# Rescheduling the mLSTM pair loop across the tensor, scalar and vector engines, with a per-head hx semaphore and a new fill table

A Trainium2 kernel in raw Bass, reviewed for correctness before it was run.

## The reference

~~~python
import jax, jax.numpy as jnp
from jax import lax
import numpy as np
D_MODEL = 1024
BATCH = 1
SEQ = 512
DEPTH = 2
DEC_BATCH = 1
DEC_SEQ = 64
PAST_LEN = 1024
CHUNK = 64
MIX = D_MODEL
A_HEADS = 8
A_KV_HEADS = 2
A_HEAD_DIM = (MIX // 2) // A_HEADS
WINDOW = 128
WINDOW_CHUNKS = WINDOW // CHUNK
ROPE_THETA = 500000.0
ROPE_DIM = A_HEAD_DIM // 4
M_HEADS = 4
M_HEAD_DIM = (MIX // 2) // M_HEADS
D_FF = 4 * D_MODEL
NORM_EPS = 1e-6
NEG = -1e30
A_Q = A_HEADS * A_HEAD_DIM
A_KV = A_KV_HEADS * A_HEAD_DIM
M_W = M_HEADS * M_HEAD_DIM
IN_COLS = A_Q + 2 * A_KV + 4 * M_W + 2 * M_HEADS
kernel_name = 'hymba_mlstm_swa_sink_streaming_step'
def rmsnorm(x, g):
    xf = x.astype(jnp.float32)
    r = lax.rsqrt(jnp.mean(xf * xf, axis=-1, keepdims=True) + NORM_EPS)
    return (xf * r * g.astype(jnp.float32)).astype(x.dtype)
def partial_rotary(x, pos):
    half = ROPE_DIM // 2
    inv = ROPE_THETA ** (-(jnp.arange(half, dtype=jnp.float32) * 2.0 / ROPE_DIM))
    ang = pos[:, None] * inv[None, :]
    cos = jnp.cos(ang)[None, :, None, :]
    sin = jnp.sin(ang)[None, :, None, :]
    xf = x.astype(jnp.float32)
    x1 = xf[..., :half]
    x2 = xf[..., half:ROPE_DIM]
    out = jnp.concatenate([x1 * cos - x2 * sin, x2 * cos + x1 * sin, xf[..., ROPE_DIM:]], axis=-1)
    return out.astype(x.dtype)
def sink_attention(q, k, v, valid, sink):
    B, N, Lq, H, d = q.shape
    G = k.shape[3]
    R = H // G
    qf = q.astype(jnp.float32).reshape(B, N, Lq, G, R, d)
    s = jnp.einsum('bnqgrd,bnkgd->bngrqk', qf, k.astype(jnp.float32)) * (d ** -0.5)
    s = jnp.where(valid[None, :, None, None, None, :], s, NEG)
    sk = sink.astype(jnp.float32).reshape(1, 1, G, R, 1, 1)
    mx = jnp.maximum(jnp.max(s, axis=-1, keepdims=True), sk)
    p = jnp.exp(s - mx)
    p = p / (jnp.sum(p, axis=-1, keepdims=True) + jnp.exp(sk - mx))
    o = jnp.einsum('bngrqk,bnkgd->bnqgrd', p, v.astype(jnp.float32))
    return o.reshape(B, N, Lq, H * d)
def banded_prompt_attention(q, k, v, sink):
    B, T, H, d = q.shape
    NC = T // CHUNK
    P = WINDOW_CHUNKS * CHUNK
    pad = ((0, 0), (P, 0), (0, 0), (0, 0))
    kc = jnp.pad(k, pad).reshape(B, NC + WINDOW_CHUNKS, CHUNK, A_KV_HEADS, d)
    vc = jnp.pad(v, pad).reshape(B, NC + WINDOW_CHUNKS, CHUNK, A_KV_HEADS, d)
    kb = jnp.concatenate([kc[:, j:j + NC] for j in range(WINDOW_CHUNKS + 1)], axis=2)
    vb = jnp.concatenate([vc[:, j:j + NC] for j in range(WINDOW_CHUNKS + 1)], axis=2)
    key_pos = (jnp.arange(NC)[:, None] - WINDOW_CHUNKS) * CHUNK + jnp.arange((WINDOW_CHUNKS + 1) * CHUNK)[None, :]
    valid = key_pos >= 0
    o = sink_attention(q.reshape(B, NC, CHUNK, H, d), kb, vb, valid, sink)
    return o.reshape(B, T, H * d)
def sample_attention(q, k_new, v_new, k_cache, v_cache, sink):
    B, S, H, d = q.shape
    kk = jnp.concatenate([k_cache.astype(k_new.dtype), k_new], axis=1)[:, None]
    vv = jnp.concatenate([v_cache.astype(v_new.dtype), v_new], axis=1)[:, None]
    valid = jnp.ones((1, kk.shape[2]), dtype=bool)
    o = sink_attention(q[:, None], kk, vv, valid, sink)
    return o.reshape(B, S, H * d)
def mlstm_chunkwise(q, k, v, ig, lf, C0, n0, m0, L):
    B, T, H, d = q.shape
    NC = T // L
    def blk(a):
        return a.astype(jnp.float32).reshape(B, NC, L, H, d).transpose(1, 0, 3, 2, 4)
    def gblk(a):
        return a.astype(jnp.float32).reshape(B, NC, L, H).transpose(1, 0, 3, 2)
    causal = jnp.tril(jnp.ones((L, L), dtype=bool))
    def step(carry, xs):
        C, n, m = carry
        qc, kc, vc, ic, fc = xs
        b = jnp.cumsum(fc, axis=-1)
        D = b[..., :, None] - b[..., None, :] + ic[..., None, :]
        D = jnp.where(causal, D, NEG)
        inter = b + m[..., None]
        mt = jnp.maximum(inter, jnp.max(D, axis=-1))
        S = jnp.einsum('bhtd,bhsd->bhts', qc, kc) * jnp.exp(D - mt[..., None])
        w_inter = jnp.exp(inter - mt)
        num = jnp.einsum('bhts,bhsd->bhtd', S, vc) + w_inter[..., None] * jnp.einsum('bhvk,bhtk->bhtv', C, qc)
        den = jnp.sum(S, axis=-1) + w_inter * jnp.einsum('bhk,bhtk->bht', n, qc)
        h = num / jnp.maximum(jnp.abs(den), jnp.exp(-mt))[..., None]
        mL = mt[..., -1]
        ws = jnp.exp(b[..., -1:] - b + ic - mL[..., None])
        decay = jnp.exp(b[..., -1] + m - mL)
        C_new = decay[..., None, None] * C + jnp.einsum('bhs,bhsv,bhsk->bhvk', ws, vc, kc)
        n_new = decay[..., None] * n + jnp.einsum('bhs,bhsk->bhk', ws, kc)
        return (C_new, n_new, mL), h
    carry0 = (C0.astype(jnp.float32), n0.astype(jnp.float32), m0.astype(jnp.float32))
    (C, n, m), hs = lax.scan(step, carry0, (blk(q), blk(k), blk(v), gblk(ig), gblk(lf)))
    h = hs.transpose(1, 0, 3, 2, 4).reshape(B, T, H, d)
    return h, C, n, m
def layer(x, pos, C0, n0, m0, k_cache, v_cache, chunk_len,
          g1, w_in, gate_b, sink, mnorm_g, w_out, g2, w_up, w_down):
    B, T, _ = x.shape
    h = rmsnorm(x, g1)
    z = h @ w_in
    sizes = [A_Q, A_KV, A_KV, M_W, M_W, M_W, M_W, M_HEADS]
    idx = [int(s) for s in np.cumsum(sizes)]
    aq, ak, av, mq, mk, mv, mo, mi, mf = jnp.split(z, idx, axis=-1)
    aq = partial_rotary(aq.reshape(B, T, A_HEADS, A_HEAD_DIM), pos)
    ak = partial_rotary(ak.reshape(B, T, A_KV_HEADS, A_HEAD_DIM), pos)
    av = av.reshape(B, T, A_KV_HEADS, A_HEAD_DIM)
    if k_cache is None:
        attn = banded_prompt_attention(aq, ak, av, sink)
        k_rows = ak[:, -WINDOW:]
        v_rows = av[:, -WINDOW:]
    else:
        attn = sample_attention(aq, ak, av, k_cache, v_cache, sink)
        k_rows = ak
        v_rows = av
    gb = gate_b.astype(jnp.float32)
    ig = mi.astype(jnp.float32) + gb[:M_HEADS]
    lf = jax.nn.log_sigmoid(mf.astype(jnp.float32) + gb[M_HEADS:])
    hm, C, n, m = mlstm_chunkwise(
        mq.reshape(B, T, M_HEADS, M_HEAD_DIM),
        mk.reshape(B, T, M_HEADS, M_HEAD_DIM) * (M_HEAD_DIM ** -0.5),
        mv.reshape(B, T, M_HEADS, M_HEAD_DIM),
        ig, lf, C0, n0, m0, chunk_len)
    hm = rmsnorm(hm, mnorm_g.reshape(M_HEADS, M_HEAD_DIM)).reshape(B, T, M_W)
    hm = hm * jax.nn.sigmoid(mo.astype(jnp.float32))
    mix = jnp.concatenate([attn.astype(x.dtype), hm.astype(x.dtype)], axis=-1)
    x = x + mix @ w_out
    u = rmsnorm(x, g2) @ w_up
    x = x + jnp.square(jax.nn.relu(u)) @ w_down
    return x, k_rows, v_rows, C, n, m
def setup_inputs(seed: int = 0) -> dict:
    key = jax.random.key(seed)
    ks = jax.random.split(key, 20)
    f32 = jnp.float32
    nrm = lambda k, s: jax.random.normal(k, s, dtype=f32)
    gate_b = jnp.concatenate([
        0.1 * nrm(ks[9], (DEPTH, M_HEADS)),
        jnp.linspace(3.0, 6.0, M_HEADS, dtype=f32)[None, :] + 0.1 * nrm(ks[10], (DEPTH, M_HEADS))], axis=-1)
    return {
        'x_prompt': nrm(ks[0], (BATCH, SEQ, D_MODEL)),
        'x_sample': nrm(ks[1], (DEC_BATCH, DEC_SEQ, D_MODEL)),
        'cache_k': nrm(ks[2], (DEPTH, DEC_BATCH, WINDOW, A_KV_HEADS, A_HEAD_DIM)),
        'cache_v': nrm(ks[3], (DEPTH, DEC_BATCH, WINDOW, A_KV_HEADS, A_HEAD_DIM)),
        'state_C': 0.1 * nrm(ks[4], (DEPTH, DEC_BATCH, M_HEADS, M_HEAD_DIM, M_HEAD_DIM)),
        'state_n': 0.1 * nrm(ks[5], (DEPTH, DEC_BATCH, M_HEADS, M_HEAD_DIM)),
        'state_m': 0.5 * nrm(ks[6], (DEPTH, DEC_BATCH, M_HEADS)),
        'norm1_g': 1.0 + 0.02 * nrm(ks[7], (DEPTH, D_MODEL)),
        'w_in': nrm(ks[8], (DEPTH, D_MODEL, IN_COLS)) * D_MODEL ** -0.5,
        'gate_b': gate_b,
        'attn_sink': 0.5 * nrm(ks[11], (DEPTH, A_HEADS)),
        'mnorm_g': 1.0 + 0.02 * nrm(ks[12], (DEPTH, M_W)),
        'w_out': nrm(ks[13], (DEPTH, MIX, D_MODEL)) * MIX ** -0.5,
        'norm2_g': 1.0 + 0.02 * nrm(ks[14], (DEPTH, D_MODEL)),
        'w_up': nrm(ks[15], (DEPTH, D_MODEL, D_FF)) * D_MODEL ** -0.5,
        'w_down': nrm(ks[16], (DEPTH, D_FF, D_MODEL)) * D_FF ** -0.5,
        'final_g': 1.0 + 0.02 * nrm(ks[17], (D_MODEL,)),
    }
def reference(x_prompt, x_sample, cache_k, cache_v, state_C, state_n, state_m,
              norm1_g, w_in, gate_b, attn_sink, mnorm_g, w_out, norm2_g, w_up, w_down, final_g):
    Bp, T, _ = x_prompt.shape
    Bs, S, _ = x_sample.shape
    pos_p = jnp.arange(T, dtype=jnp.float32)
    pos_s = jnp.arange(S, dtype=jnp.float32) + float(PAST_LEN)
    zC = jnp.zeros((Bp, M_HEADS, M_HEAD_DIM, M_HEAD_DIM), jnp.float32)
    zn = jnp.zeros((Bp, M_HEADS, M_HEAD_DIM), jnp.float32)
    zm = jnp.zeros((Bp, M_HEADS), jnp.float32)
    yp, ys = x_prompt, x_sample
    pk, pv, pC, pn, pm = [], [], [], [], []
    sk, sv, sC, sn, sm = [], [], [], [], []
    for l in range(DEPTH):
        w = (norm1_g[l], w_in[l], gate_b[l], attn_sink[l], mnorm_g[l], w_out[l], norm2_g[l], w_up[l], w_down[l])
        yp, k_r, v_r, C, n, m = layer(yp, pos_p, zC, zn, zm, None, None, CHUNK, *w)
        pk.append(k_r); pv.append(v_r); pC.append(C); pn.append(n); pm.append(m)
        ys, k_r, v_r, C, n, m = layer(ys, pos_s, state_C[l], state_n[l], state_m[l], cache_k[l], cache_v[l], S, *w)
        sk.append(k_r); sv.append(v_r); sC.append(C); sn.append(n); sm.append(m)
    y_prompt = rmsnorm(yp, final_g)
    y_sample = rmsnorm(ys, final_g)
    return (y_prompt, y_sample,
            jnp.stack(pk), jnp.stack(pv), jnp.stack(pC), jnp.stack(pn), jnp.stack(pm),
            jnp.stack(sk), jnp.stack(sv), jnp.stack(sC), jnp.stack(sn), jnp.stack(sm))
_drawn_inputs = setup_inputs
def setup_inputs(seed=0):
    import zlib
    import numpy as np
    out = dict(_drawn_inputs(seed))
    spreads = {}
    factors = {'attn_sink': 8.0, 'mnorm_g': 5.29, 'final_g': 8.245, 'norm2_g': 2.972}
    for name, (base, spread) in spreads.items():
        noise = np.random.default_rng([zlib.crc32(name.encode()), seed]).standard_normal(out[name].shape)
        drawn = base * np.exp(spread * noise) if base else spread * noise
        out[name] = __import__('jax').numpy.asarray(drawn.astype(out[name].dtype))
    for name, factor in factors.items():
        out[name] = (out[name] * factor).astype(out[name].dtype)
    return out
~~~

## The kernel before

This version passed the check below.

Parts that the change does not touch are left out, as marked.

~~~python
from contextlib import ExitStack
import concourse.bass as bass
from concourse import mybir
F32 = mybir.dt.float32
F32R = mybir.dt.float32r
ALU = mybir.AluOpType
ACT = mybir.ActivationFunctionType
AX = mybir.AxisListType
P = 128
DM = 1024
KT = DM // P
SEQ, DEC = 512, 64
T = SEQ + DEC
HALF = T // 2
DEPTH = 2
L = 64
NC = T // L
SAMPLE = NC - 1
NP = (NC + 1) // 2
WIN = 128
AH, AG, AD = 8, 2, 64
AJ = AH // AG
MH, MD = 4, 128
AQ, AKV, MW = AH * AD, AG * AD, MH * MD
COL_K, COL_V = AQ, AQ + AKV
COL_MQ = AQ + 2 * AKV
COL_MK, COL_MV, COL_MO = COL_MQ + MW, COL_MQ + 2 * MW, COL_MQ + 3 * MW
COL_GATE = COL_MQ + 4 * MW
GATE_AT = P - 2 * MH
FF = 4 * DM
GROUPS = FF // DM
EPS = 1e-6
A_SCALE = float(AD) ** -0.5
K_SCALE = float(MD) ** -0.5
ROPE_DIM = AD // 4
E_TOP, E_LOW = 1e30, 1e-36
PAST = 1024
S_GATE = 0
S_AK, S_AV = 1, 2
S_AQ = 3
S_MK, S_MQ, S_MO, S_MV = 7, 11, 15, 19
S_WOA, S_WOM = 23, 27
S_MLP = 31
SLOTS = S_MLP + GROUPS * KT
TILES = SLOTS + 8
PAIRS = (S_MLP + 1) // 2 + GROUPS * KT
UP = GROUPS * KT // 2
C_ID, C_ONE, C_COS, C_SIN = 0, 128, 256, 832
C_R = 1408
R_SEL, R_ROW, R_NEG, R_ID = 0, 1024, 1536, 2048
R_COLS = 2176
R_BLOCK = 64 + 4
# ... lines 53 to 69 left out
    for h in range(MH):
        for which, base in ((h, 0), (MH + h, 64)):
            r[base + h, R_SEL + which * P:R_SEL + (which + 1) * P] = 1.0
            r[base + 32 + h, R_SEL + which * P:R_SEL + (which + 1) * P] = 1.0
        r[h, R_ROW + h * P:R_ROW + (h + 1) * P] = 1.0
        r[32 + h, R_ROW + h * P:R_ROW + (h + 1) * P] = 1.0
        r[:, R_NEG + h * P:R_NEG + (h + 1) * P] = np.tril(np.full((P, P), -1e30, np.float32), -1)
    r[:, R_ID:R_ID + P] = np.eye(P)
    return c
S_FILL = 6
A_FILL = (9, 3, 1)
P_FILL = (2, 2)
M_FILL = (2, 2, 2)
M_LAST = (2, 1, 0)
def hymba_step(nc, inputs, outs):
    (x_prompt, x_sample, cache_k, cache_v, state_C, state_n, state_m, norm1_g, w_in, gate_b,
     attn_sink, mnorm_g, w_out, norm2_g, w_up, w_down, final_g, const) = inputs
    (y_prompt, y_sample, p_k, p_v, p_C, p_n, p_m, s_k, s_v, s_C, s_n, s_m) = outs
    with ExitStack() as ctx:
        def sem(name):
            return ctx.enter_context(nc.semaphore(name))
        base = (nc.sbuf_base + 63) // 64 * 64
        top = [base]
        def place(name, shape, dt=F32, where=None):
            size = 4
            for n in shape[1:]:
# ... lines 96 to 135 left out
        rconst = place("rconst", [P, R_COLS], F32R)
        ncr = place("ncr", [P, T], F32R)
        acl = place("acl", [P, T + L], F32R)
        last_sq = place("last_sq", [P, T], where=xl_off)
# ... lines 140 to 142 left out
        g9 = place("g9", [P, 6 * 16])
        gT = place("gT", [P, NP, 3, MH])
        gD = place("gD", [P, NP * MH])
        small = place("small", [P, 64])
        kout = place("kout", [P, 2, P])
        arena = top[0]
        vwin = place("vwin", [P, NC, P])
        kcT = place("kcT", [P, WIN])
        kraw = place("kraw", [P, WIN])
# ... lines 152 to 154 left out
        pT2 = place("pT2", [P, AJ * P], where=tmp_off + AJ * 2 * P * 4)
        end = top[0]
        top[0] = arena
        ktok = place("ktok", [P, MH, MD])
# ... lines 159 to 161 left out
        sw = place("sw", [P, MH, P], where=kT_off)
        hx = place("hx", [P, MH, MD + 1], where=xl_off)
        hs = place("hs", [P, MH, MD], where=xl_off + T * 4)
        top[0] = max(top[0], end)
        cout = place("cout", [P, 2, MH * MD], where=arena)
        s21 = place("s21", [P, 2, 4, P], where=arena)
# ... lines 168 to 178 left out
        h_sum, h_m2, h_rs, h_sq, h_den = (att_s[:, MH * i:MH * (i + 1)] for i in range(5))
        three = lambda bank, r: psum[0:r, bank, 0:3 * (MD + 1)].rearrange("p (h d) -> p h d", h=3)
        def gain(n, k):
            r = 2 * DEPTH if n == 2 * DEPTH else n // 2 + (DEPTH if n % 2 else 0)
            return gains[:, r * KT + k:r * KT + k + 1]
        psum = ctx.enter_context(nc.psum_tensor("psum", [P, 8, 512], F32))
# ... lines 185 to 224 left out
        s_ownc = sem("s_ownc")
        s_own, s_old, s_hx, s_sqh = sem("s_own"), sem("s_old"), sem("s_hx"), sem("s_sqh")
        s_hs, s_back = sem("s_hs"), sem("s_back")
        s_u, s_st = sem("s_u"), sem("s_st")
        s_s2, s_rs, s_hm, s_hmh, s_hmd = sem("s_s2"), sem("s_rs"), sem("s_hm"), sem("s_hmh"), sem("s_hmd")
# ... lines 230 to 232 left out
        s_lhalf, s_lx, s_xgh = sem("s_lhalf"), sem("s_lx"), sem("s_xgh")
        s_xg, s_yt, s_yed, s_yea = sem("s_xg"), sem("s_yt"), sem("s_yed"), sem("s_yea")
        s_kvo, s_mo, s_cno, s_yo = sem("s_kvo"), sem("s_mo"), sem("s_cno"), sem("s_yo")
        def tile_of(s):
            return s if s < S_WOA else (S_WOA + 2 * (s - S_WOA) if s < S_MLP else s + 8)
        def end_tile(g):
            return TILES * (g // SLOTS) + tile_of(g % SLOTS + 1)
        landed, got = {}, [0, 0]
        for n in range(PAIRS * DEPTH):
            got[n % 2] += 16 * {2: 4, 3: 4, 12: 2, 13: 2}.get(n % PAIRS, 1)
            landed[n] = got[n % 2]
        fills = {}
        def plan_fills(kind, first, end, steps, counts, at_last):
            u = first
            for c in range(steps):
                for i, n in enumerate(at_last if c == steps - 1 else counts):
                    fills[kind, c, i] = (u, min(u + n, end))
                    u = min(u + n, end)
            fills[kind, steps, 0] = (u, end)
        fills["s", 0, 0] = (8 * S_MK, 8 * S_MK + S_FILL)
        plan_fills("a", 8 * S_MK + S_FILL, 8 * S_WOA, NC, A_FILL, A_FILL)
        fills["p", 0, 0] = (8 * S_WOA, 8 * S_WOA + P_FILL[0])
        fills["p", 0, 1] = (8 * S_WOA + P_FILL[0], 8 * S_WOA + sum(P_FILL))
        plan_fills("m", 8 * S_WOA + sum(P_FILL), 8 * S_WOM, NP, M_FILL, M_LAST)
        def slots_done(kind, c, i):
            a, b = fills[kind, c, i]
            return range(-(-(a + 1) // 8) - 1, b // 8) if b > a else range(0)
        def tiles_done(kind, c, i):
            return [(u // 8, u % 8 // 4, u % 8 == 7) for u in range(*fills[kind, c, i])
                    if u % 8 == 7 or (u >= 8 * S_WOA and u % 8 == 3)]
        def gate_pieces(c, i):
            done = []
            for cc in range(NC):
                for ii in range(3):
                    ready = 4 * (min(max(fills["a", cc, ii][1] // 8, S_MO), S_MV) - S_MO)
                    now = range(len(done), min(ready, len(done) + 1))
# ... lines 269 to 273 left out
        def x_ready(n, k):
            if n == 0:
                return (s_x0a if k % 2 else s_x0), k // 2 + 1
            l, second = (n - 1) // 2, n % 2
            return s_evac, TILES * l + (S_WOA + 8 if second else TILES - 8) + k + 1
        def keys(c):
            return WIN + L if c >= 2 else (c + 1) * L
        def n_pt1(l, c):
            return (NC - 1) * l + max(c - 1, 0)
        def n_pt2(l, c):
            return (NC - 1) * l + (c if c < 2 else c - 1)
        def rows(p):
            return L if p == NP - 1 else P
        def pair_cols(p):
            return slice(p * P, p * P + rows(p))
        def old_state(p):
            return 2 if p == NP - 1 else (p - 1) % 2
# ... lines 291 to 407 left out
        def _(act):
# ... lines 409 to 413 left out
            A = nc.scalar.activation
# ... lines 415 to 484 left out
            for l in range(DEPTH):
# ... lines 486 to 519 left out
                act.dma_start(s_v[l, 0].rearrange("t g d -> t (g d)"), vwin[0:DEC, SAMPLE, :]).then_inc(s_kvo, 16)
                def fill(kind, c, i):
                    for s in slots_done(kind, c, i):
                        split(g0 + s + 2)
                        if S_MO <= s < S_MV:
                            act.wait_ge(s_evac, TILES * l + s + 1)
                            A(z[:, 12 + s - S_MO, :], z[:, 12 + s - S_MO, :], ACT.Exp, scale=-1.0).then_inc(s_moe, 1)
                fill("s", 0, 0)
                for c in range(NC):
                    a, nk = NC * l + c, keys(c)
                    act.wait_ge(s_neg, a + 1)
                    if c or l:
# ... lines 532 to 556 left out
                    fill("a", c, 2)
                ch = lambda b, p: psum[:, b, 0:MH * rows(p)].rearrange("p (h t) -> p h t", h=MH)
                tt = lambda buf, p: buf[:, 0:MH * rows(p)].rearrange("p (h t) -> p h t", h=MH)
                def scores_exp(p):
                    r = rows(p)
                    act.wait_ge(s_e, NP * l + p + 1)
                    A(eexp[0:r, :, 0:r], ch(5, p)[0:r], ACT.Exp).then_inc(s_ex, 1)
                def token_major(p, dst, arrived, done):
                    r = rows(p)
                    act.wait_ge(arrived, NP * l + p + 1)
                    A(dst[0:r, :, 0:MD], psum[0:r, 7, :].rearrange("p (h d) -> p h d", h=MH), ACT.Copy).then_inc(done, 1)
                def own_part(p):
                    r = rows(p)
                    act.wait_ge(s_own, NP * l + p + 1)
                    A(hx[0:r, 0:3], three(6, r), ACT.Copy).then_inc(s_ownc, 1)
                def head_squares(p):
                    r = rows(p)
                    act.wait_ge(s_hx, NP * l + p + 1)
                    for h in range(MH):
                        ins = A(hs[0:r, h, :], hx[0:r, h, 0:MD], ACT.Square, accum_out=h_sum[0:r, h:h + 1])
                    ins.then_inc(s_sqh, 1)
                def head_factor(p):
                    r = rows(p)
                    act.wait_ge(s_s2, NP * l + p + 1)
                    link(A(h_rs[0:r], h_m2[0:r], ACT.Ln))
                    link(A(h_rs[0:r], h_rs[0:r], ACT.Exp, scale=-0.5))
                    A(h_sq[0:r], h_rs[0:r], ACT.Square, scale=0.5 ** 0.5).then_inc(s_rs, 1)
                def finish(p):
                    act.wait_ge(s_hm, NP * l + p + 1)
                    A(hid_h[:, MH:2 * MH, pair_cols(p)], tt(tmp[2], p), ACT.Copy).then_inc(s_hmh, 1)
                act.wait_ge(s_kvo, 16 * 6 * (l + 1))
                scores_exp(0)
                token_major(0, ktok, s_tk, s_kev)
                fill("a", NC, 0)
                fill("p", 0, 0)
                token_major(0, vtok, s_tv, s_vev)
                fill("p", 0, 1)
                for p in range(NP):
                    if p:
                        own_part(p)
                        finish(p - 1)
                    fill("m", p, 0)
                    head_squares(p)
                    if p < NP - 1:
                        token_major(p + 1, vtok, s_tv, s_vev)
                    fill("m", p, 1)
                    head_factor(p)
                    if p < NP - 1:
                        scores_exp(p + 1)
                        token_major(p + 1, ktok, s_tk, s_kev)
                    fill("m", p, 2)
                fill("m", NP, 0)
                finish(NP - 1)
                act.wait_ge(s_co, 2 * (l + 1))
                for w, (co, no) in enumerate(((p_C, p_n), (s_C, s_n))):
                    act.dma_start(co[l, 0].rearrange("h v k -> v h k"),
                                  cout[:, w, :].rearrange("p (h k) -> p h k", h=MH)).then_inc(s_cno, 16)
                    act.dma_start(no[l, 0], kout[0:MH, w, :]).then_inc(s_cno, 16)
                slot_m, tile_m = g0 + S_MLP, TILES * l + S_MLP + 8
                bank_c = 2 * ((tile_m + 1) % 2)
                def up_hi_raw(g, pi):
# ... lines 618 to 675 left out
                def squares(k):
                    if k >= 3:
                        act.wait_ge(s_sa, 6 * l + k - 2)
                    A((ssum, rms, sqr)[0 if k == 0 else 1 + k % 2][:], x[:, k, :], ACT.Square).then_inc(s_sq, 1)
                def group(g, first=False, last=False):
                    if first:
                        first_pair()
# ... lines 683 to 808 left out
        def _(dve):
# ... lines 810 to 814 left out
            V = nc.vector
# ... lines 816 to 867 left out
            for k in range(1, 4):
                norm_tile(0, k)
            def add_squares(first, end):
                for k in range(first, end):
                    dve.wait_ge(s_sqa, k + 1)
# ... lines 873 to 902 left out
            for l in range(DEPTH):
# ... lines 904 to 983 left out
                def gates_score_rows():
                    V.tensor_scalar(ncr[0:MH, :], row(6), -1.0, None, ALU.mult)
                    link(V.tensor_copy(acl[0:MH, 0:T], row(3)))
                    V.scalar_tensor_tensor(ncr[32:32 + MH, :], row(6), -1.0, f(ncr[0:MH, :]), ALU.mult, ALU.subtract)
                    V.tensor_tensor(acl[32:32 + MH, 0:T], row(3), f(acl[0:MH, 0:T]), ALU.subtract)
                def gates_parts():
# ... lines 990 to 1008 left out
                V.tensor_copy(kcT[:], psum[:, 7, 3 * P:4 * P]).then_inc(s_setd, 1)
                def gate_of(c, i):
                    for h, n in gate_pieces(c, i):
                        zz = z[:, 12 + h, n * T // 4:(n + 1) * T // 4]
# ... lines 1013 to 1015 left out
                        V.tensor_scalar(zz, zz, gains[:, 40 + MH * l + h:41 + MH * l + h], None, ALU.mult).then_inc(s_moz, 1)
                def fill(kind, c, i, early=True, late=True):
                    for s, m, whole in tiles_done(kind, c, i):
                        if not early:
                            pass
                        elif s < S_WOA:
                            tile = s - S_MK + (4 if S_MO <= s < S_MV else -4 if s >= S_MV else 0)
                            plain(s, z[:, tile, :], K_SCALE if s < S_MQ else None)
                        else:
                            add_x(t0 + tile_of(s) + m, 2 * (s - S_WOA) + m)
                        if whole and late:
                            split(g0 + s + 2)
                fill("s", 0, 0)
                for c in range(NC):
                    a, nk = NC * l + c, keys(c)
                    dve.wait_ge(s_sc, a + 1)
                    for b in range(2):
# ... lines 1033 to 1045 left out
                    fill("a", c, 0)
                    gate_of(c, 0)
                    dve.wait_ge(s_T, a + 1)
                    if nk != WIN:
                        V.tensor_copy(pT2[:], psum[:, 7, :]).then_inc(s_pt2, 1)
                    fill("a", c, 1)
                    gate_of(c, 1)
                    if c < 5:
                        (gates_sums, gates_maxima, gates_exponents, gates_parts, gates_score_rows)[c]()
                    dve.wait_ge(s_aoh, a + 1)
                    cs = slice(c * L, (c + 1) * L)
                    V.tensor_tensor(hid_l[:, 0:AJ, cs], psum[:, 6, 0:AJ * L].rearrange("p (j q) -> p j q", j=AJ),
                                    f(hid_h[:, 0:AJ, cs]), ALU.subtract).then_inc(s_ao, 1)
                    if c == 4:
                        dve.wait_ge(s_gt, l + 1)
                        for q in range(3):
                            V.tensor_copy(gT[:, 0:NP - 1, q, :], psum[:, 7, 0:(NP - 1) * R_BLOCK].rearrange(
                                "p (n c) -> p n c", n=NP - 1)[:, :, 32 * q:32 * q + MH])
                            V.tensor_copy(gT[0:L, NP - 1, q, :],
                                          psum[0:L, 7, (NP - 1) * R_BLOCK + 32 * q:(NP - 1) * R_BLOCK + 32 * q + MH])
                        V.tensor_copy(gD[:], psum[:, 7, 384:384 + NP * MH]).then_inc(s_gtd, 1)
                    fill("a", c, 2)
                    gate_of(c, 2)
                ch = lambda b, p: psum[:, b, 0:MH * rows(p)].rearrange("p (h t) -> p h t", h=MH)
                tt = lambda buf, p: buf[:, 0:MH * rows(p)].rearrange("p (h t) -> p h t", h=MH)
                def weighted(p):
                    r = rows(p)
                    dve.wait_ge(s_swp, NP * l + p + 1)
                    dve.wait_ge(s_ex, NP * l + p + 1)
# ... lines 1075 to 1077 left out
                def new_state(p):
                    r = rows(p)
                    dve.wait_ge(s_own, NP * l + p + 1)
                    dve.wait_ge(s_u, NP * l + p + 1)
                    if p:
                        dve.wait_ge(s_st, NP * l + p)
                    V.tensor_copy(hx[0:r, 3], psum[0:r, 5, 0:MD + 1])
                    for h in range(MH):
                        new = psum[:, 4, h * (MD + 1):(h + 1) * (MD + 1)] if h < 3 else psum[:, 5, 2 * (MD + 1):3 * (MD + 1)]
                        if p == 0:
                            ins = V.tensor_copy(cst[:, 0, h], new)
                        else:
                            ins = V.scalar_tensor_tensor(cst[:, p % 2, h], cst[:, old_state(p), h],
                                                         gD[:, p * MH + h:p * MH + h + 1], new, ALU.mult, ALU.add)
                    ins.then_inc(s_st, 1)
                def heads(p):
                    r = rows(p)
                    if p == 0:
                        dve.wait_ge(s_own, NP * l + 1)
                        V.tensor_copy(hx[0:r, 0:3], three(6, r)).then_inc(s_hx, 1)
                    else:
                        dve.wait_ge(s_ownc, (NP - 1) * l + p)
                        dve.wait_ge(s_old, (NP - 1) * l + p)
                        for h in range(MH):
                            old = (psum[0:r, 7, h * (MD + 1):(h + 1) * (MD + 1)] if h < 3
                                   else psum[0:r, 5, MD + 1:2 * (MD + 1)])
                            ins = V.scalar_tensor_tensor(hx[0:r, h], old, gT[0:r, p, 1, h:h + 1], hx[0:r, h], ALU.mult, ALU.add)
                        ins.then_inc(s_hx, 1)
                def head_sums(p):
                    r = rows(p)
                    dve.wait_ge(s_hx, NP * l + p + 1)
                    den = hx[0:r, :, MD]
                    link(V.scalar_tensor_tensor(h_den[0:r], den, EPS, den, ALU.mult, ALU.mult))
                    link(V.tensor_tensor(h_den[0:r], h_den[0:r], gT[0:r, p, 2, :], ALU.max))
                    dve.wait_ge(s_sqh, NP * l + p + 1)
                    V.scalar_tensor_tensor(h_m2[0:r], h_sum[0:r], 1.0 / MD, h_den[0:r], ALU.mult, ALU.add).then_inc(s_s2, 1)
                def scaled(p):
                    r = rows(p)
                    dve.wait_ge(s_rs, NP * l + p + 1)
                    dve.wait_ge(s_s2, NP * l + p + 1)
                    link(V.scalar_tensor_tensor(h_sq[0:r], h_sq[0:r], -1.0, h_m2[0:r], ALU.mult, ALU.mult))
                    link(V.scalar_tensor_tensor(h_rs[0:r], h_sq[0:r], 1.5, h_rs[0:r], ALU.add, ALU.mult))
                    V.tensor_tensor(hs[0:r], hx[0:r, :, 0:MD],
                                    h_rs[0:r].rearrange("p (h o) -> p h o", o=1).to_broadcast([r, MH, MD]),
                                    ALU.mult).then_inc(s_hs, 1)
                def gated(p):
                    dve.wait_ge(s_back, NP * l + p + 1)
                    V.tensor_tensor(tt(tmp[2], p), ch(7, p), z[:, 12:16, pair_cols(p)], ALU.mult).then_inc(s_hm, 1)
                def low_part(p):
                    dve.wait_ge(s_hmh, NP * l + p + 1)
                    V.tensor_tensor(hid_l[:, MH:2 * MH, pair_cols(p)], tt(tmp[2], p), f(hid_h[:, MH:2 * MH, pair_cols(p)]),
                                    ALU.subtract).then_inc(s_hmd, 1)
                weighted(0)
                gate_of(NC, 0)
                fill("a", NC, 0)
                fill("p", 0, 0)
                fill("p", 0, 1)
                gate_of(NC, 1)
                for p in range(NP):
                    new_state(p)
                    if p:
                        gated(p - 1)
                    fill("m", p, 0)
                    heads(p)
                    if p:
                        low_part(p - 1)
                    head_sums(p)
                    fill("m", p, 1)
                    scaled(p)
                    if p < NP - 1:
                        weighted(p + 1)
                        fill("m", p, 2)
                fill("m", NP - 1, 2)
                fill("m", NP, 0, late=False)
                gated(NP - 1)
                for w in range(2):
                    dve.wait_ge(s_ct, 2 * (l + 1))
                    V.tensor_copy(cout[:, w, :], psum[:, 6 - w, :])
                    V.tensor_copy(kout[0:MH, w, :], psum[0:MH, 4, w * P:(w + 1) * P]).then_inc(s_co, 1)
                    if w == 0:
                        low_part(NP - 1)
                fill("m", NP, 0, early=False)
                tile_m, slot_m = t0 + S_MLP + 8, g0 + S_MLP
                hid0 = 8 * GROUPS * l
# ... lines 1162 to 1174 left out
                def up_lo_a22(u, pi):
                    dve.wait_ge(s_uh, 4 * u + 4)
                    V.tensor_tensor(w6_l[:], raw_of(pi)[:, 4:8, P:2 * P], f(w6_h[:]), ALU.subtract).then_inc(s_uw, 1)
                def up_sums(g, pi, v, swapped=False):
                    u, raw = UP * l + 4 * g + pi, raw_of(pi)
                    a11, a12, a21, a22 = (raw[:, 4 * j:4 * j + 4, i * P:(i + 1) * P] for i in range(2) for j in range(2))
# ... lines 1181 to 1215 left out
                def first_pair():
# ... lines 1217 to 1232 left out
                    sum_rounded(3, 5)
                def group(g, first=False, last=False):
                    if first:
                        first_pair()
# ... lines 1237 to 1328 left out
                dve.wait_ge(s_tf, 7 * l + 1)
                dve.wait_ge(s_evac, t0 + tile_of(S_WOM) + 6)
                second_sum(0)
                second_sum(1)
# ... lines 1333 to 1335 left out
                add_wom(6)
                dve.wait_ge(s_evac, t0 + tile_of(S_WOM) + 7)
                second_sum(2)
                sum_rounded(1, 2, 0, 2)
                norm_tile(n, 6)
                add_wom(7)
                dve.wait_ge(s_evac, t0 + tile_of(S_WOM) + 8)
                second_sum(3)
                norm_tile(n, 7)
# ... lines 1345 to 1383 left out
        def _(pe):
            M = nc.tensor.matmul
            TR = nc.tensor.transpose
# ... lines 1387 to 1402 left out
            def unit(l, u):
                s, e = u // 8, u % 8
                g = SLOTS * l + s
                if e == 0:
                    pe.wait_ge(s_lo, g + 1)
                    if s == S_WOA:
                        pe.wait_ge(s_ao, NC * (l + 1))
                if s < S_WOA:
                    t, k, first, last = TILES * l + s, e, e == 0, e == 7
# ... lines 1412 to 1427 left out
            def wom_first(l):
                g, t = SLOTS * l + S_WOM, TILES * l + tile_of(S_WOM)
                pe.wait_ge(s_lo, g + 1)
                for a in range(2):
                    pe.wait_ge(s_hmd, NP * (l + 1) if a else NP * l + -(-HALF // P))
                    for m in range(2):
# ... lines 1434 to 1440 left out
                        if a:
                            ins.then_inc(s_tile, 1)
            def fill(l, kind, c, i):
                for u in range(*fills[kind, c, i]):
                    unit(l, u)
# ... lines 1446 to 1472 left out
            for l in range(DEPTH):
                for u in range(8):
                    unit(l, u)
                    if l == 0 and u == 1:
# ... lines 1477 to 1481 left out
                        pe.wait_ge(s_x0a, 2)
                for u in range(8, 8 * S_MK):
                    if u == (8 if l else 12):
                        sum_squares(2 * l)
# ... lines 1486 to 1501 left out
                pe.wait_ge(s_rot, 5 * (l + 1))
                for c in range(NC):
                    a, nk = NC * l + c, keys(c)
                    for j in range(AJ):
                        for g in range(AG):
# ... lines 1507 to 1523 left out
                    if n_pt2(l, c):
                        pe.wait_ge(s_pt2, n_pt2(l, c))
                    old = nk // P * P
                    o4 = psum[:, 6, 0:AJ * L].rearrange("p (j q) -> p j q", j=AJ)
                    of_group = lambda probs, g: probs[:, g * AJ * L:(g + 1) * AJ * L].rearrange("p (j q) -> p j q", j=AJ)
                    for j in range(AJ):
                        if old:
                            ins = TR(psum[:, 6, j * P:(j + 1) * P], prob[:, j, 0:P], ident)
                        if nk != WIN:
                            ins = TR(psum[:, 7, j * P:(j + 1) * P], prob[:, j, old:old + P], ident)
                    ins.then_inc(s_T, 1)
                    fill(l, "a", c, 1)
                    if old:
                        pe.wait_ge(s_pt1, n_pt1(l, c) + 1)
                        older = vcache[:] if c == SAMPLE else vwin[:, max(c - 2, 0), :]
                        for g in range(AG):
                            ins = M(o4[g * AD:(g + 1) * AD], older[:, g * AD:(g + 1) * AD], of_group(pT1, g), start=True, stop=nk == WIN)
                    if nk != WIN:
                        pe.wait_ge(s_pt2, n_pt2(l, c) + 1)
                        for g in range(AG):
                            ins = M(o4[g * AD:(g + 1) * AD], vwin[:, c, g * AD:(g + 1) * AD], of_group(pT2, g), start=not old, stop=True)
                    ins.then_inc(s_pv, 1)
                    if c == 4:
                        pe.wait_ge(s_g4, l + 1)
                        pe.wait_ge(s_zclear, 1)
                        for p in range(NP):
                            r = L if p == NP - 1 else P
                            TR(psum[0:r, 7, p * R_BLOCK:(p + 1) * R_BLOCK], z[0:R_BLOCK, 13, p * P:p * P + r],
                               ident[0:R_BLOCK, 0:R_BLOCK])
                        M(psum[:, 7, 384:384 + NP * MH], ones[0:MH, :], g9[0:MH, 48:48 + NP * MH], start=True, stop=True).then_inc(s_gt, 1)
                    fill(l, "a", c, 2)
                sel = lambda i: rconst[:, R_SEL + i * P:R_SEL + (i + 1) * P]
                head = lambda p, h: slice(h * rows(p), (h + 1) * rows(p))
                wide = lambda at, p: rconst[:, at:at + MH * P].rearrange("p (h t) -> p h t", h=MH)[:, :, 0:rows(p)]
                def scores(p):
                    r, cs = rows(p), pair_cols(p)
                    e5 = psum[:, 5, 0:MH * r].rearrange("p (h t) -> p h t", h=MH)
                    if p:
                        pe.wait_ge(s_st, NP * l + p)
                    for h in range(MH):
                        ins = M(psum[0:r, 4, head(p, h)], z[:, h, cs], z[:, 4 + h, cs], start=True, stop=True)
                    ins.then_inc(s_swp, 1)
                    if p:
                        pe.wait_ge(s_hx, NP * l + p)
                    M(e5, rconst[:, R_ID:R_ID + P], wide(R_NEG, p), start=True, stop=False)
                    M(e5, acl[:, p * P:(p + 1) * P], wide(R_ROW, p), start=False, stop=False)
                    for h in range(MH):
                        ins = M(psum[:, 5, head(p, h)], sel(h), ncr[:, cs], start=False, stop=h == MH - 1)
                    ins.then_inc(s_e, 1)
                def token_major(p, tile, signal):
                    r = rows(p)
                    for h in range(MH):
                        ins = TR(psum[0:r, 7, h * MD:(h + 1) * MD], z[:, tile + h, pair_cols(p)], ident)
                    ins.then_inc(signal, 1)
                part = lambda r, bank, n: psum[0:r, bank, n * (MD + 1):(n + 1) * (MD + 1)]
                def own_keys(p):
                    a, r = NP * l + p, rows(p)
                    pe.wait_ge(s_sw, a + 1)
                    pe.wait_ge(s_vev, a + 1)
                    for h in range(MH):
                        ins = M(part(r, 6, h) if h < 3 else part(r, 5, 0), sw[0:r, h, 0:r], vtok[0:r, h], start=True, stop=True)
                    ins.then_inc(s_own, 1)
                def state_parts(p):
                    a, r = NP * l + p, rows(p)
                    pe.wait_ge(s_kev, a + 1)
                    pe.wait_ge(s_wv, a + 1)
# ... lines 1590 to 1592 left out
                def from_state(p):
                    a, r = NP * l + p, rows(p)
                    pe.wait_ge(s_hm, a)
                    pe.wait_ge(s_st, a)
                    for h in range(MH):
                        ins = M(part(r, 7, h) if h < 3 else part(r, 5, 1), z[:, 4 + h, pair_cols(p)], cst[:, old_state(p), h],
                                start=True, stop=True)
                    ins.then_inc(s_old, 1)
                def back(p):
                    r = rows(p)
                    pe.wait_ge(s_hs, NP * l + p + 1)
                    for h in range(MH):
                        ins = TR(psum[:, 7, head(p, h)], hs[0:r, h], ident[0:r, 0:r])
                    ins.then_inc(s_back, 1)
                pe.wait_ge(s_evac, TILES * l + S_MO)
                pe.wait_ge(s_rcon, 1)
                scores(0)
                token_major(0, 0, s_tk)
                fill(l, "a", NC, 0)
                fill(l, "p", 0, 0)
                pe.wait_ge(s_kev, NP * l + 1)
                pe.wait_ge(s_evac, TILES * l + S_WOA)
                token_major(0, 8, s_tv)
                fill(l, "p", 0, 1)
                pe.wait_ge(s_ao, NC * (l + 1))
                for p in range(NP):
                    a = NP * l + p
                    own_keys(p)
                    state_parts(p)
                    if p:
                        back(p - 1)
                    fill(l, "m", p, 0)
                    if p:
                        from_state(p)
                    fill(l, "m", p, 1)
                    if p < NP - 1:
                        pe.wait_ge(s_hx, a + 1)
                        token_major(p + 1, 8, s_tv)
                        scores(p + 1)
                        pe.wait_ge(s_vev, a + 2)
                        token_major(p + 1, 0, s_tk)
                    fill(l, "m", p, 2)
                fill(l, "m", NP, 0)
                pe.wait_ge(s_st, NP * (l + 1))
                pe.wait_ge(s_hx, NP * (l + 1))
                for w in range(2):
                    for h in range(MH):
                        TR(psum[:, 6 - w, h * P:(h + 1) * P], cst[:, 1 - w, h, 0:MD], ident)
                    TR(psum[0:MH, 4, w * P:(w + 1) * P], cst[:, 1 - w, :, MD], ident).then_inc(s_ct, 1)
                back(NP - 1)
                wom_first(l)
                for u in range(8 * S_WOM + 8, 8 * S_MLP):
                    unit(l, u)
                tile_m, slot_m, hid0 = TILES * l + S_MLP + 8, SLOTS * l + S_MLP, 8 * GROUPS * l
                bank_d, bank_c = 2 * (tile_m % 2), 2 * ((tile_m + 1) % 2)
                def up_pair(g, pi, first=False, swapped=False):
                    u = UP * l + 4 * g + pi
                    wa, wb = slot_m % 2, (slot_m + 1) % 2
# ... lines 1651 to 1656 left out
                    def product(bank, weights, moving, start):
                        for k in range(4):
                            (hi, lo), (mh, ml) = weights(k), moving(k)
                            out = psum[:, bank, 0:HALF]
                            M(out, hi, mh, start=start and k == 0, stop=False, skip_group_check=not start)
                            M(out, hi, ml, start=False, stop=False, skip_group_check=not start)
                            ins = M(out, lo, mh, start=False, stop=k == 3, skip_group_check=not start)
                        ins.then_inc(s_pr, 1)
                    a, c, d = 6 + pi % 2, bank_c + pi % 2, bank_d + pi % 2
# ... lines 1666 to 1676 left out
                    if first:
                        pe.wait_ge(s_tl, 5 * l + 2)
                    product(a, lambda k: s_21(k, 0), lambda k: sum_x(k, 1), False)
                    pe.wait_ge(s_fc, u + (2 if first else 1))
                    if pi < 2:
# ... lines 1682 to 1687 left out
                    if first:
                        pe.wait_ge(s_tl, 5 * l + 4)
                    product(a, lambda k: s_34(k, 0), lambda k: sum_x(k, 2), False)
                    pe.wait_ge(s_snap, 4 * u + 3)
                    product(c, lambda k: s_34(k, 1), lambda k: block_x(k, 1, 1), False)
                    pe.wait_ge(s_uw, 4 * u + 4)
                    pe.wait_ge(s_snap, 4 * u + 4)
                    if first:
                        pe.wait_ge(s_tl, 5 * l + 5)
                    product(a, lambda k: (w6_h[:, k], w6_l[:, k]), lambda k: sum_x(k, 3), False)
                def down_tile(g, i):
                    pe.wait_ge(s_lo, slot_m + 8 * g + i + 1)
# ... lines 1700 to 1797 left out
_INS = ["x_prompt", "x_sample", "cache_k", "cache_v", "state_C", "state_n", "state_m", "norm1_g", "w_in", "gate_b",
        "attn_sink", "mnorm_g", "w_out", "norm2_g", "w_up", "w_down", "final_g"]
_OUTS = [(1, SEQ, DM), (1, DEC, DM)] + [(DEPTH, 1, WIN, AG, AD)] * 2 + [
    (DEPTH, 1, MH, MD, MD), (DEPTH, 1, MH, MD), (DEPTH, 1, MH)] + [(DEPTH, 1, DEC, AG, AD)] * 2 + [
    (DEPTH, 1, MH, MD, MD), (DEPTH, 1, MH, MD), (DEPTH, 1, MH)]
def kernel(**inputs):
# ... lines 1804 to 1809 left out
    ins = [nc.dram_tensor(name, a.shape, F32, kind="ExternalInput").ap() for name, a in arrays.items()]
    outs = [nc.dram_tensor(f"out_{i}", shape, F32, kind="ExternalOutput").ap() for i, shape in enumerate(_OUTS)]
# ... lines 1812 to 1815 left out
~~~

## The change

The change shortens the chain from one mLSTM pair to the next. The score product for pair p+1 is split from its exponents and issued as soon as bank 4 is free, and the exponential and `weighted(p+1)` move ahead of the head normalisation of pair p. `s_hx` now counts heads instead of pairs, so the scalar engine can square a head as soon as that head is combined. `M_FILL` becomes a table with one row per pair, so the output-projection filler units fit the new gaps.

~~~diff
--- before.py
+++ after.py
@@ -78,10 +78,9 @@
     return c
 S_FILL = 6
 A_FILL = (9, 3, 1)
 P_FILL = (2, 2)
-M_FILL = (2, 2, 2)
-M_LAST = (2, 1, 0)
+M_FILL = ((2, 1, 2), (2, 2, 2), (2, 2, 2), (2, 2, 2), (2, 1, 0))
 def hymba_step(nc, inputs, outs):
     (x_prompt, x_sample, cache_k, cache_v, state_C, state_n, state_m, norm1_g, w_in, gate_b,
      attn_sink, mnorm_g, w_out, norm2_g, w_up, w_down, final_g, const) = inputs
     (y_prompt, y_sample, p_k, p_v, p_C, p_n, p_m, s_k, s_v, s_C, s_n, s_m) = outs
@@ -241,20 +240,20 @@
         for n in range(PAIRS * DEPTH):
             got[n % 2] += 16 * {2: 4, 3: 4, 12: 2, 13: 2}.get(n % PAIRS, 1)
             landed[n] = got[n % 2]
         fills = {}
-        def plan_fills(kind, first, end, steps, counts, at_last):
+        def plan_fills(kind, first, end, steps, counts):
             u = first
             for c in range(steps):
-                for i, n in enumerate(at_last if c == steps - 1 else counts):
+                for i, n in enumerate(counts[c]):
                     fills[kind, c, i] = (u, min(u + n, end))
                     u = min(u + n, end)
             fills[kind, steps, 0] = (u, end)
         fills["s", 0, 0] = (8 * S_MK, 8 * S_MK + S_FILL)
-        plan_fills("a", 8 * S_MK + S_FILL, 8 * S_WOA, NC, A_FILL, A_FILL)
+        plan_fills("a", 8 * S_MK + S_FILL, 8 * S_WOA, NC, [A_FILL] * NC)
         fills["p", 0, 0] = (8 * S_WOA, 8 * S_WOA + P_FILL[0])
         fills["p", 0, 1] = (8 * S_WOA + P_FILL[0], 8 * S_WOA + sum(P_FILL))
-        plan_fills("m", 8 * S_WOA + sum(P_FILL), 8 * S_WOM, NP, M_FILL, M_LAST)
+        plan_fills("m", 8 * S_WOA + sum(P_FILL), 8 * S_WOM, NP, M_FILL)
         def slots_done(kind, c, i):
             a, b = fills[kind, c, i]
             return range(-(-(a + 1) // 8) - 1, b // 8) if b > a else range(0)
         def tiles_done(kind, c, i):
@@ -567,13 +566,14 @@
                     A(dst[0:r, :, 0:MD], psum[0:r, 7, :].rearrange("p (h d) -> p h d", h=MH), ACT.Copy).then_inc(done, 1)
                 def own_part(p):
                     r = rows(p)
                     act.wait_ge(s_own, NP * l + p + 1)
+                    act.wait_ge(s_hs, NP * l + p)
                     A(hx[0:r, 0:3], three(6, r), ACT.Copy).then_inc(s_ownc, 1)
                 def head_squares(p):
                     r = rows(p)
-                    act.wait_ge(s_hx, NP * l + p + 1)
                     for h in range(MH):
+                        act.wait_ge(s_hx, MH * (NP * l + p) + h + 1)
                         ins = A(hs[0:r, h, :], hx[0:r, h, 0:MD], ACT.Square, accum_out=h_sum[0:r, h:h + 1])
                     ins.then_inc(s_sqh, 1)
                 def head_factor(p):
                     r = rows(p)
@@ -599,11 +599,12 @@
                     head_squares(p)
                     if p < NP - 1:
                         token_major(p + 1, vtok, s_tv, s_vev)
                     fill("m", p, 1)
+                    if p < NP - 1:
+                        scores_exp(p + 1)
                     head_factor(p)
                     if p < NP - 1:
-                        scores_exp(p + 1)
                         token_major(p + 1, ktok, s_tk, s_kev)
                     fill("m", p, 2)
                 fill("m", NP, 0)
                 finish(NP - 1)
@@ -1093,20 +1094,20 @@
                 def heads(p):
                     r = rows(p)
                     if p == 0:
                         dve.wait_ge(s_own, NP * l + 1)
-                        V.tensor_copy(hx[0:r, 0:3], three(6, r)).then_inc(s_hx, 1)
+                        V.tensor_copy(hx[0:r, 0:3], three(6, r)).then_inc(s_hx, MH)
                     else:
                         dve.wait_ge(s_ownc, (NP - 1) * l + p)
                         dve.wait_ge(s_old, (NP - 1) * l + p)
                         for h in range(MH):
                             old = (psum[0:r, 7, h * (MD + 1):(h + 1) * (MD + 1)] if h < 3
                                    else psum[0:r, 5, MD + 1:2 * (MD + 1)])
-                            ins = V.scalar_tensor_tensor(hx[0:r, h], old, gT[0:r, p, 1, h:h + 1], hx[0:r, h], ALU.mult, ALU.add)
-                        ins.then_inc(s_hx, 1)
+                            V.scalar_tensor_tensor(hx[0:r, h], old, gT[0:r, p, 1, h:h + 1], hx[0:r, h], ALU.mult,
+                                                   ALU.add).then_inc(s_hx, 1)
                 def head_sums(p):
                     r = rows(p)
-                    dve.wait_ge(s_hx, NP * l + p + 1)
+                    dve.wait_ge(s_hx, MH * (NP * l + p + 1))
                     den = hx[0:r, :, MD]
                     link(V.scalar_tensor_tensor(h_den[0:r], den, EPS, den, ALU.mult, ALU.mult))
                     link(V.tensor_tensor(h_den[0:r], h_den[0:r], gT[0:r, p, 2, :], ALU.max))
                     dve.wait_ge(s_sqh, NP * l + p + 1)
@@ -1131,22 +1132,24 @@
                 gate_of(NC, 0)
                 fill("a", NC, 0)
                 fill("p", 0, 0)
                 fill("p", 0, 1)
-                gate_of(NC, 1)
                 for p in range(NP):
                     new_state(p)
                     if p:
                         gated(p - 1)
-                    fill("m", p, 0)
                     heads(p)
                     if p:
                         low_part(p - 1)
+                    else:
+                        gate_of(NC, 1)
+                    fill("m", p, 0)
                     head_sums(p)
                     fill("m", p, 1)
+                    if p < NP - 1:
+                        weighted(p + 1)
                     scaled(p)
                     if p < NP - 1:
-                        weighted(p + 1)
                         fill("m", p, 2)
                 fill("m", NP - 1, 2)
                 fill("m", NP, 0, late=False)
                 gated(NP - 1)
@@ -1556,20 +1559,22 @@
                 head = lambda p, h: slice(h * rows(p), (h + 1) * rows(p))
                 wide = lambda at, p: rconst[:, at:at + MH * P].rearrange("p (h t) -> p h t", h=MH)[:, :, 0:rows(p)]
                 def scores(p):
                     r, cs = rows(p), pair_cols(p)
-                    e5 = psum[:, 5, 0:MH * r].rearrange("p (h t) -> p h t", h=MH)
                     if p:
                         pe.wait_ge(s_st, NP * l + p)
                     for h in range(MH):
                         ins = M(psum[0:r, 4, head(p, h)], z[:, h, cs], z[:, 4 + h, cs], start=True, stop=True)
                     ins.then_inc(s_swp, 1)
+                def exponents(p):
+                    a, r = NP * l + p, rows(p)
+                    e5 = psum[:, 5, 0:MH * r].rearrange("p (h t) -> p h t", h=MH)
                     if p:
-                        pe.wait_ge(s_hx, NP * l + p)
+                        pe.wait_ge(s_hx, MH * a)
                     M(e5, rconst[:, R_ID:R_ID + P], wide(R_NEG, p), start=True, stop=False)
                     M(e5, acl[:, p * P:(p + 1) * P], wide(R_ROW, p), start=False, stop=False)
                     for h in range(MH):
-                        ins = M(psum[:, 5, head(p, h)], sel(h), ncr[:, cs], start=False, stop=h == MH - 1)
+                        ins = M(psum[:, 5, head(p, h)], sel(h), ncr[:, pair_cols(p)], start=False, stop=h == MH - 1)
                     ins.then_inc(s_e, 1)
                 def token_major(p, tile, signal):
                     r = rows(p)
                     for h in range(MH):
@@ -1606,8 +1611,9 @@
                     ins.then_inc(s_back, 1)
                 pe.wait_ge(s_evac, TILES * l + S_MO)
                 pe.wait_ge(s_rcon, 1)
                 scores(0)
+                exponents(0)
                 token_major(0, 0, s_tk)
                 fill(l, "a", NC, 0)
                 fill(l, "p", 0, 0)
                 pe.wait_ge(s_kev, NP * l + 1)
@@ -1625,17 +1631,19 @@
                     if p:
                         from_state(p)
                     fill(l, "m", p, 1)
                     if p < NP - 1:
-                        pe.wait_ge(s_hx, a + 1)
+                        scores(p + 1)
+                        pe.wait_ge(s_hx, MH * (a + 1))
                         token_major(p + 1, 8, s_tv)
-                        scores(p + 1)
+                        exponents(p + 1)
+                    fill(l, "m", p, 2)
+                    if p < NP - 1:
                         pe.wait_ge(s_vev, a + 2)
                         token_major(p + 1, 0, s_tk)
-                    fill(l, "m", p, 2)
                 fill(l, "m", NP, 0)
                 pe.wait_ge(s_st, NP * (l + 1))
-                pe.wait_ge(s_hx, NP * (l + 1))
+                pe.wait_ge(s_hx, MH * NP * (l + 1))
                 for w in range(2):
                     for h in range(MH):
                         TR(psum[:, 6 - w, h * P:(h + 1) * P], cst[:, 1 - w, h, 0:MD], ident)
                     TR(psum[0:MH, 4, w * P:(w + 1) * P], cst[:, 1 - w, :, MD], ident).then_inc(s_ct, 1)
~~~

## The check

The check is the build for the chip, then a run in the instruction-level simulator with its race detector on. The run must end, and the outputs must be finite and agree with the reference within bounds. The ways it can end:

A. it passes
B. a data race: two accesses to the same memory (SBUF, PSUM or DRAM) that nothing orders, a PSUM bank conflict among them
C. a semaphore race: a wait that different increments can meet, or an increment or clear that is not ordered with a wait and can change what the wait sees
D. deadlock or hang: instructions wait on each other for ever, whether the build finds the cycle, the simulator stops, or the run times out
E. NaN or inf turns up in an output or on the way
F. wrong values: finite, but they differ from the reference by more than the check allows
G. a read of memory that was never written or still holds another tile's data, or an access out of bounds
H. the build refuses the kernel: no space, an operand or instruction that the hardware rules do not allow, or a check of the builder such as low-precision accumulation
I. the chip stops the program with an error

## The review, before the run

**`hx`, the riskiest buffer.** `weighted(p+1)` now precedes `scaled(p)`, so `s_own` for p+1 no longer implies that `scaled(p)` has read `hx`. The new `act.wait_ge(s_hs, NP * l + p)` in `own_part(p)` restores this: count NP·l+p means `scaled(p-1)` of this layer is done. `new_state(p)` writes `hx[0:r, 3]` after `scaled(p-1)` in vector order. The scalar engine's read of that head was closed by the `s_sqh` wait in `head_sums(p-1)`.

**`s_hx` counts.** Pair 0 adds `MH` in one instruction; later pairs add four ones. That is 20 per layer on both paths.
- The wait `MH * (NP * l + p) + h + 1` follows head h. For p=0, values 1 to 4 are all met by the single +4, and head 3 was copied earlier by `new_state(0)`.
- `head_sums` waits 4(5l+p+1), `exponents(p)` waits 4a, the loop waits 4(a+1) and the tail waits 20(l+1). All match.
- Only the vector engine increments `s_hx`, so no wait has two possible sources.

**`hs`.** `head_squares(p)` overwrites what `back(p-1)` read. Its first wait needs the first combine of `heads(p)`, which waits `s_old`. `from_state(p)` follows `back(p-1)` on the tensor engine, so this is closed.

**PSUM.**
- Bank 4: `scores(p+1)` no longer waits for `s_hx`, but waits `s_st` at 5l+p+1, the end of `new_state(p)`. `weighted(p)` finished before `own_keys(p)`.
- Bank 5: `exponents(p+1)` waits for every `heads(p)` read. `own_keys(p+1)` waits `s_sw`, which follows `s_ex`.
- `from_state(p)` waits `s_hm`, raised by `gated(p-1)`, which still follows `new_state(p)`.
- Bank 6: `own_keys(p+1)` waits `s_vev`, after `own_part(p)` in scalar order. For p=0, `s_sw` follows `heads(0)`.
- Bank 7: token-major v waits all four heads; token-major k waits `s_vev`; `back` follows the `s_kev` wait in `state_parts`.

**`sw`, `eexp`.** `weighted(p+1)` waits `s_swp`, raised after `own_keys(p)` on the tensor engine. `scores_exp(p+1)` follows `s_e`, after the `s_sw` wait for pair p.

**Fill table.** NP is 5 and the table has five rows. Units run from 188: 5+6+6+6+3 ends at 214, leaving (214, 216). Tiles end at 191 (m,0,2), 195 (1,1), 199 (2,0), 203 (2,2), 207 (3,1), 211 (4,0) and 215 (tail). `slots_done` gives 23, 24, 25, 26 at 191, 199, 207, 215, once each.

**Deadlock.** Vector `heads(p)` now precedes its `fill("m", p, 0)`, while the tensor engine fills before `from_state(p)`. That tensor fill must therefore not need the same vector fill.
- With two tiles in flight, as the bank formulas suggest, unit 200 in (2,0) needs tile 195 from (1,1) and the split made at (0,2).
- Unit 212 in (4,0) needs tile 207 from (3,1).
- Unit 204 in (2,2) needs tile 199 from (2,0), which waits on nothing later on the tensor engine than `from_state(2)`, issued before (2,2).
- Unit 208 in (3,1) needs tile 203 from (2,2) and split 26 from (2,0).

On the scalar engine, `scores_exp(p+1)` before `head_factor(p)` needs only `s_hx` and `exponents(p+1)`. `weighted(p+1)` then proceeds, and `scaled(p)` follows `s_rs`. No cycle.

**Gate.** `gate_of(NC, 1)` now follows `heads(0)`, still ahead of `scaled(0)`. `gated(0)` waits `s_back`, which depends on that.

**Numerics.** Arithmetic and accumulation order within each group are unchanged.

**Least trusted.** `V.tensor_copy(hx[0:r, 0:3], three(6, r)).then_inc(s_hx, MH)` is the only visible compute increment other than 1. The Trainium skill's main page states that compute semaphores increment by 1. The value is an explicit argument, and the page on hangs shows nothing that forbids a larger one, but a builder refusal is possible. An `s_hx` wait in the omitted lines is the other residue; every visible use was converted.

A 0.78, B 0.05, C 0.02, D 0.04, E 0.01, F 0.02, G 0.01, H 0.06, I 0.01

Forecast: A

## The result

The version failed with a data race.

~~~text
RaceCondition: Single-core race (core 0)
WRITE(hx_99) without proper synchronization with prior op READ(hx_99) which is DVE instruction #319, but this WRITE is only synchronized with DVE instructions through #318.
Prior Instruction I-3363 : DVE TensorTensor wait:S[s_dve]>=99 out=[dt.float32@hs_100_set:[[512, 128], [1, 512]]] in=[dt.float32@hx_99_set:[[516, 128], [129, 4], [1, 128]], dt.float32@small_85_set+40:[[64, 128], [1, 4], [0, 128]]] op=AluOpType.mult  update:S[s_hs]++1
Current Instruction I-3371 : DVE TensorCopy wait:S[s_st]>=1 out=[dt.float32@hx_99_set+387:[[516, 128], [1, 129]]] in=[dt.float32@psum_set+2560:[[4096, 128], [1, 129]]] 
~~~

## The repair

A later version passed the same check. Against the failing version:

~~~diff
--- before.py
+++ after.py
@@ -1076,18 +1076,20 @@
                     if p == 0:
                         V.memset(vtok[:, :, MD:MD + 1], 1.0)
                     V.tensor_tensor(sw[0:r, :, 0:r], ch(4, p)[0:r], eexp[0:r, :, 0:r], ALU.mult).then_inc(s_sw, 1)
                 def new_state(p):
                     r = rows(p)
                     dve.wait_ge(s_own, NP * l + p + 1)
                     dve.wait_ge(s_u, NP * l + p + 1)
                     if p:
                         dve.wait_ge(s_st, NP * l + p)
+                    if l or p:
+                        dve.wait_ge(s_hs, NP * l + p)
                     V.tensor_copy(hx[0:r, 3], psum[0:r, 5, 0:MD + 1])
                     for h in range(MH):
                         new = psum[:, 4, h * (MD + 1):(h + 1) * (MD + 1)] if h < 3 else psum[:, 5, 2 * (MD + 1):3 * (MD + 1)]
                         if p == 0:
                             ins = V.tensor_copy(cst[:, 0, h], new)
                         else:
                             ins = V.scalar_tensor_tensor(cst[:, p % 2, h], cst[:, old_state(p), h],
                                                          gD[:, p * MH + h:p * MH + h + 1], new, ALU.mult, ALU.add)
                     ins.then_inc(s_st, 1)
~~~

## Why

**The two accesses.** The tool's prior instruction is a DVE TensorTensor that multiplies `hx` by a broadcast `[P, 4]` slice of `small` into `hs` and raises `s_hs`. That is the last line of `scaled(p)`. The current instruction is a DVE TensorCopy from `psum` offset 2560 to `hx` offset 387. The first number is 5·512, bank 5 column 0; the second is 3·129, head 3. So it is `V.tensor_copy(hx[0:r, 3], psum[0:r, 5, 0:MD + 1])` in `new_state`.

Its wait `S[s_st]>=1` is `dve.wait_ge(s_st, NP * l + p)` with 5l+p = 1, so l = 0 and p = 1. The prior read, before it in DVE order, is `scaled(0)`. The hazard is write after read: head 3 of pair 1 over the `hx` that pair 0's normalisation reads.

**What ordered them before.** DVE ran `scaled(p)` and then `weighted(p+1)`, whose product raises `s_sw`. The tensor engine's `own_keys(p+1)` waits on `pe.wait_ge(s_sw, a + 1)` and raises `s_own`, and `new_state(p+1)` waits on `s_own`. That round trip carried the completion of a DVE instruction later than the read.

**What the change did.** `weighted(p + 1)` moved ahead of `scaled(p)`. `s_sw`, and so `s_own`, now proves only DVE work before `scaled(p)`. The other waits do not replace it:
- `s_u` appears to come from `state_parts`, which waits on `s_kev` and on `s_wv`, whose source is left out. The scalar engine raises `s_kev` after `head_factor(p)`, whose wait is `s_s2`, raised before `scaled(p)`.
- `s_st` at 1 is raised by `new_state(0)`, earlier still.
- `own_part` gained `act.wait_ge(s_hs, NP * l + p)`, which orders the scalar engine's write of heads 0 to 2. `new_state` does not wait for `own_part`.

The message says the copy is synchronized through #318 while the read is #319. This fits the TensorTensor's own wait `S[s_dve]>=99` on the `link` line just before it. The body of `link` is left out, so the identity of #318 is inferred.

**The repair.** `dve.wait_ge(s_hs, NP * l + p)` in `new_state(p)` waits for the count raised by `scaled(p-1)`. At l = 0, p = 1 that is 1, which is exactly the prior instruction's update. It makes the write wait for completion of the conflicting read, so it supplies the missing order rather than hiding the pair. It adds no cycle, because the increment comes from an earlier instruction in the same queue.

The guard `if l or p` skips only the wait for zero. At l = 1, p = 0 the wait appears redundant: in layer 0, `gated(NP - 1)` already waits on `s_back`, and `back(NP - 1)` waits on `s_hs` at 5.

**What has nothing to do with it.** The repaired version keeps the `s_hx` count per head, the increment by `MH`, the `M_FILL` table, the split of `scores` from `exponents`, and the moved `gate_of` and `fill` calls. It passed with all of them.

**Not settled.** The run reports one race. The visible lines give the later trips, p = 2 to 4, the same missing wait, but whether a left-out line orders any of them is not shown. Restoring `weighted(p + 1)` after `scaled(p)` should also bring back the old order; not run.

## On a chip

No harm on the chip is shown. The skill's VectorE page reports stale reads between unsynchronised DVE instructions, but those are reads after writes; it measures no case of a later DVE write overtaking an earlier DVE read. By the code, `fill("m", 0, 2)` completes the tile that ends at unit 191, so `add_x` and `split` calls stand between the two instructions, which makes an overtaking look unlikely for this pair without ruling it out. For the next pair that argument is missing: `fill("m", 1, 2)` covers units 197 and 198 and completes no tile, so the visible code puts no instruction between `scaled(1)` and `new_state(2)`.

## The review in hindsight

The review found the broken dependency and then closed it for only one of the two engines that write `hx`. It said that "`s_own` for p+1 no longer implies that `scaled(p)` has read `hx`" and credited the new wait in `own_part`, which is right for the scalar engine's write. For the other writer it wrote "`new_state(p)` writes `hx[0:r, 3]` after `scaled(p-1)` in vector order." That takes queue order on one engine as completion order, and it is the exact pair the detector reported.

The code argued against this. DVE waits on semaphores that DVE itself raises: `dve.wait_ge(s_st, NP * l + p)` in `new_state`, `dve.wait_ge(s_s2, NP * l + p + 1)` in `scaled`, and apparently the `link(...)` calls, whose body is left out. Following `new_state(1)`'s waits back through `own_keys(1)` to `weighted(1)` ends before `scaled(0)` in the new order.

The counts for `s_hx`, the fill arithmetic and the deadlock analysis are consistent with the repaired version, which kept those parts and passed. The place named as least trusted, the increment by `MH`, did no harm in the check: the repaired version keeps it and passed. B received 0.05.

## What to carry to other kernels

When an instruction is moved past another on the same engine, list every later access that was ordered through the moved instruction's semaphore, including accesses by that same engine. For the race detector in this run, program order alone did not order the DVE write after the earlier DVE read; in the versions that passed, a wait that traces back to a semaphore raised by the read itself or by a later DVE instruction did. If a buffer has several writers, a new wait added for one engine's write is a reason to check what orders each of the others.
